# A change to a kernel

A Trainium2 kernel in raw Bass. Each change is traced through the code before it is run; then its result is given, and at the end why.

## The inputs

From the reference program:

~~~python
D_MODEL = 2048
BATCH = 1
SEQ = 256
DEPTH = 1
HEAD_DIM = 128
N_HEADS_DSA = 8
N_HEADS_MOBA = 8
KV_LATENT = 256
IDX_HEADS = 16
IDX_DIM = 64
DSA_TOPK_MAX = 256
MOBA_BLOCK = 256
MOBA_TOPK_MAX = 3
N_MEM = 256
N_HEADS_MEM = 4
D_FF = -(-8 * D_MODEL // (3 * 256)) * 256
ATTN_Q_BLOCK = 128
MOBA_Q_BLOCK = 64
DSA_WIDTH = N_HEADS_DSA * HEAD_DIM
MOBA_WIDTH = N_HEADS_MOBA * HEAD_DIM
MEM_WIDTH = N_HEADS_MEM * HEAD_DIM
SPLIT_SIZES = (DSA_WIDTH, KV_LATENT, IDX_HEADS * IDX_DIM, IDX_DIM, IDX_HEADS,
               MOBA_WIDTH, MOBA_WIDTH, MOBA_WIDTH, D_MODEL, D_MODEL)
IN_WIDTH = sum(SPLIT_SIZES)
ALPHA = (2.0 * DEPTH) ** 0.25
BETA = (8.0 * DEPTH) ** -0.25
LN_EPS = 1e-5
D_MIX = D_MODEL
D_FOURIER = D_MIX // 2
N_FOURIER_GROUPS = 4
FOURIER_GROUP = D_FOURIER // N_FOURIER_GROUPS
D_MLSTM = D_MIX - D_FOURIER
N_MLSTM_HEADS = 4
HEAD_V = D_MLSTM // N_MLSTM_HEADS
HEAD_QK = HEAD_V // 2
D_QK = N_MLSTM_HEADS * HEAD_QK
N_GATES = 4 * N_MLSTM_HEADS
CHUNK = 64
def setup_inputs(seed=0):
    out = dict(first_inputs(seed))
    for name, value in second_inputs(seed + 1).items():
        if name != "x":
            out[name + "_2"] = value
    return out
def setup_inputs(seed=0):
    import zlib
    import numpy as np
    out = dict(_drawn_inputs(seed))
    spreads = {}
    factors = {'b_gate': 8.0,
     'kv_norm_g': 8.0,
     'idx_k_norm_g': 8.0,
     'idx_k_norm_b': 8.0,
     'norm1_w_2': 8.0,
     'mlstm_norm_w_2': 28.144,
     'norm2_w_2': 8.0,
     'b_conv_2': 8.0,
     'norm_f_w_2': 7.681}
    for name, (base, spread) in spreads.items():
        noise = np.random.default_rng([zlib.crc32(name.encode()), seed]).standard_normal(out[name].shape)
        drawn = base * np.exp(spread * noise) if base else spread * noise
        out[name] = __import__('jax').numpy.asarray(drawn.astype(out[name].dtype))
    for name, factor in factors.items():
        out[name] = (out[name] * factor).astype(out[name].dtype)
    return out
~~~

## The kernel

This version passes the check below. Parts that the changes do not touch are left out, as marked.

~~~python
from contextlib import ExitStack
import numpy as np
import concourse.bass as bass
from concourse import mybir
F32 = mybir.dt.float32
F32R = mybir.dt.float32r
BF16 = mybir.dt.bfloat16
I32 = mybir.dt.int32
ALU = mybir.AluOpType
ACT = mybir.ActivationFunctionType
AX_X = mybir.AxisListType.X
P = 128
S = 256
T = S // P
D = 2048
KT = D // P
HD = 128
HEADS = 8
HEADS_MEM = 4
# ... lines 20 to 28 left out
ADA = 6 * D // P
# ... lines 30 to 62 left out
AT, G = starts(TILES)
CH, _ = starts(CHUNKS)
SRC, _ = starts(WIDE)
# ... lines 66 to 73 left out
        self.eng, self.sem, self.n, self.i, self.per = eng, sem, 0, None, 0
# ... lines 75 to 86 left out
def two_blocks(nc, x, xt, memt, stream, w_ada, cols, ln_cols, rows, ln_g, ln_b, norm_f, c_row, gate_bias, dft, out, max_store, gate_store):
    with ExitStack() as ctx:
        def sem(name):
            return ctx.enter_context(nc.semaphore(name))
        place = [16512]
        def sb(name, shape, dt=F32, offset=None):
            here = place[0] if offset is None else offset
            if offset is None:
                size = int(np.prod(shape[1:])) * (2 if dt == BF16 else 4)
                place[0] += -(-size // 32) * 32
            return nc.alloc_sbuf_tensor_at(name, shape, dt, offset=here)
        raw = [sb(f"raw{s}", [P, D]) for s in range(4)]
        whi = sb("whi", [P, 4, 1024], F32R)
        wlo = sb("wlo", [P, 4, 1024], F32R)
        at_shi = place[0]
# ... lines 102 to 107 left out
        res = sb("res", [P, T, D])
        col = sb("col", [P, NCOL])
        scale_col = sb("scale_col", [P, KT])
        small = sb("small", [P, 128])
        at_pool = place[0] + SHIFT + (at_shi - place[0]) % 1024
        at_pool2 = at_pool + 49152
# ... lines 114 to 119 stand in the diff
        beta = sb("beta", [P, D], F32, at_xlo + 8192)
        def behind(name, blocks, at, dt=F32R):
            lead = (32 - BEHIND) // 4
# ... lines 123 to 127 left out
        vall = sb("vall", [P, T, D], F32, at_pool + 32768)
        xT = sb("xT", [P, KT, S], F32, at_pool + 32768)
        mhi = behind("mhi", KT, at_pool)
        mlo = behind("mlo", KT, at_pool + 16384)
        mem_part = sb("mem_part", [P, KT // 2, S], F32, at_xhi + 8192)
# ... lines 133 to 158 left out
        vm = sb("vm", [P, T, HEADS_MEM * HD])
# ... lines 160 to 172 left out
        mod = sb("mod", [P, ADA])
# ... lines 174 to 188 left out
        xn = sb("xn", [P, T, D], F32, at_pool)
# ... lines 190 to 218 left out
        ps = ctx.enter_context(nc.psum_tensor("ps", [P, 8, 512], F32))
# ... lines 220 to 253 left out
        hi_ready = sem("hi_ready")
        lo_ready = sem("lo_ready")
        weights_used = sem("weights_used")
        pair_read = [sem(f"pair_read{p}") for p in range(2)]
# ... lines 258 to 260 left out
        mhi_ready = sem("mhi_ready")
        mlo_ready = sem("mlo_ready")
# ... lines 263 to 291 left out
        chunk_ready = [sem(f"chunk_ready{t}") for t in range(T)]
        scale_ready = sem("scale_ready")
# ... lines 294 to 296 left out
        mem_scaled = sem("mem_scaled")
        mem_rows_ready = sem("mem_rows_ready")
        res_ready = sem("res_ready")
# ... lines 300 to 305 stand in the diff
        ck_squared = sem("ck_squared")
        ck_ready = sem("ck_ready")
        kn_ready = sem("kn_ready")
# ... lines 309 to 372 left out
        def through(g, half=2):
            return 2 * g + half
        def pair(c):
            return ps[:, 2 * (c % 2):2 * (c % 2) + 2, :].rearrange("p b n -> p (b n)")
        def reads(c):
            return c // 2 + 1
# ... lines 379 to 382 left out
        def _(sp):
            def tokens_in(b, blocks):
                sp.dma_start(xT[:, 2 * b:2 * b + 2 * blocks], xt[:, 2 * b:2 * b + 2 * blocks]).then_inc(xT_landed[b], 16)
            def first_half_in(g):
                sp.dma_start(raw[g][:, 0:D // 2], stream[g, :, 0:D // 2]).then_inc(first_half_landed[g], 16)
            def second_half_in(g):
                sp.dma_start(raw[g][:, D // 2:D], stream[g, :, D // 2:D]).then_inc(raw_landed[g], 16)
# ... lines 390 to 399 left out
            sp.dma_start(raw[3][:], stream[3]).then_inc(raw_landed[3], 16)
            with sp.Fori(0, G // 4 - 1) as i:
                for s in range(4):
                    sp.wait_ge(lo_ready, at(2 * s + 2, i, 8))
                    sp.dma_start(raw[s][:], stream[at(s + 4, i, 4)]).then_inc(raw_landed[s], 16)
            for g in range(G // 4 * 4, G):
                sp.wait_ge(lo_ready, 2 * (g - 4) + 2)
                sp.dma_start(raw[g % 4][:], stream[g]).then_inc(raw_landed[g % 4], 16)
            def write(t, k):
                sp.dma_start(out[t * P:(t + 1) * P, cut(k)], xn[:, t, cut(k)]).then_inc(out_landed, 16)
# ... lines 410 to 423 left out
        def _(pool):
# ... lines 425 to 446 left out
            def ada_turns(n0, turns, per):
                with pool.Fori(0, turns) as i:
                    for s in range(per):
                        pool.wait_ge(ada_used, at(n0 + s - 1, i, per))
                        pool.wait_ge(built, 10)
# ... lines 452 to 457 stand in the diff
            ada_turns(first + 2, up_turns, 2)
            pool.wait_ge(ln_landed, 64)
            for t in range(T):
                for k in range(4):
                    ada_turns(first + 2 + 2 * (up_turns + 4 * t + k), 1, 2)
                    pool.tensor_tensor(res[:, t, cut(k)], res[:, t, cut(k)], gamma_mem[:, cut(k)], ALU.mult).then_inc(mem_scaled, 1)
                    pool.wait_ge(mem_scaled, 4 * t + k + 1)
# ... lines 465 to 470 stand in the diff
            pool.memset(tri[:], 1.0).then_inc(built, 1)
            pool.memset(lv[:, :, :, DV:DV + 2], 1.0).then_inc(built, 1)
# ... lines 473 to 492 left out
            pool.wait_ge(weights_used, through(AT["out2"] - 1))
# ... lines 494 to 498 left out
            for k in range(2):
                pool.wait_ge(added, 8 * 3 + k + 1)
                pool.tensor_tensor(xn[:, 0, cut(k)], res[:, 0, cut(k)], gamma[:, cut(k)], ALU.mult).then_inc(first_weighted, 1)
        @block.scalar
        def _(act):
            order = Order(act, act_order)
            act.dma_start(raw[0][:, 0:D // 2], stream[0, :, 0:D // 2]).then_inc(first_half_landed[0], 16)
            def params_in_place():
                act.wait_ge(consts_landed, 32)
            def upper(g, i=None, per=0, halves=(0, 1), slot_of=None):
                if g >= G:
                    return
                for half in halves:
# ... lines 512 to 516 left out
                    if slot_of is not None:
                        act.wait_ge(weights_used, 2 * slot_of + half + 1)
                    elif h >= 4:
                        act.wait_ge(weights_used, at(h - 3, i, 2 * per))
                    act.activation(whi[:, h % 4], raw[g % 4][:, 1024 * half:1024 * half + 1024], ACT.Copy)\
                       .then_inc(hi_ready, 1)
            def x_first_upper(b):
                if b in xT_landed:
                    act.wait_ge(xT_landed[b], 16)
                act.activation(blocks_of(xhi, 1, b), xT[:, 2 * b:2 * b + 2], ACT.Copy).then_inc(xhi_ready, 1)
# ... lines 527 to 531 left out
            def x_upper_scaled(n, b, scale, shift):
                if b % 2 == 0:
# ... lines 534 to 536 left out
                    for f in range(2):
                        k = 2 * b + f
                        order.mark(act.activation(modulated[:, 0, S * f:S * f + S], ps[:, 4 + b % 4, S * f:S * f + S], ACT.Identity,
                                                  bias=shift[:, k:k + 1], scale=scale[:, k:k + 1]))
# ... lines 541 to 543 left out
                act.activation(blocks_of(xhi, n, b), modulated[:, b % 2].rearrange("p (k t) -> p k t", k=2), ACT.Copy)\
                   .then_inc(xhi_ready, 1)
            def edge_square(e, t, k):
# ... lines 547 to 549 left out
                act.activation(ps[:, 4 * t + k], res[:, t, cut(k)], ACT.Square, bias=shift_of(t) if e < 2 else 0.0,
                               accum_out=square_sums(t, k, 1)).then_inc(edge_sq, 1)
            def edge_squares(e, t, k0=0, k1=4):
                for k in range(k0, k1):
                    edge_square(e, t, k)
            def normed_squares(t):
                for k in range(4):
                    act.wait_ge(normed[t], k + 1)
                    act.activation(ps[:, 4 * t + k], res[:, t, cut(k)], ACT.Square, accum_out=square_sums(t, k, 1))\
                       .then_inc(edge_sq, 1)
            def centred_rows():
                act.wait_ge(offset_ready, 1)
# ... lines 562 to 570 stand in the diff
                act.activation(root_of(t), spread(t), ACT.Sqrt, scale=4.0).then_inc(edge_root, 1)
            def second_upper_of_next(g):
                act.wait_ge(weights_used, 2 * (g - 4) + 5)
                act.activation(whi[:, (2 * g + 1) % 4], raw[g % 4][:, 1024:2048], ACT.Copy).then_inc(hi_ready, 1)
            def first_uppers(n, scale, shift):
                def scaled(dst, k, bank):
                    return act.activation(dst, ps[:, bank, 0:S], ACT.Identity, bias=shift[:, k:k + 1], scale=scale[:, k:k + 1])
                act.wait_ge(first_T, n - 2)
                scaled(block_of(xhi, n, 0), 0, 4).then_inc(first_hi, 1)
                act.wait_ge(xT_done, 8 * (n - 2) + 1)
                scaled(block_of(xhi, n, 1), 1, 6).then_inc(xhi_ready, 1)
                act.wait_ge(xT_done, 8 * (n - 2) + 2)
                order.mark(scaled(modulated[:, 1, 0:S], 2, 5))
                scaled(modulated[:, 1, S:2 * S], 3, 7).then_inc(odd_modulated, 1)
                order.wait()
                act.wait_ge(odd_modulated, 4 * (n - 3) + 1)
                act.activation(blocks_of(xhi, n, 1), modulated[:, 1].rearrange("p (k t) -> p k t", k=2), ACT.Copy)\
                   .then_inc(xhi_ready, 1)
            def upper_of_next(g):
                upper(g, halves=(0,), slot_of=g - 4)
            def second_squares(e, g):
                edge_squares(e, 1, 0, 2)
                upper_of_next(g)
# ... lines 594 to 601 stand in the diff
                    upper(g + (b + 2) // 2, halves=(b % 2,))
            def read_out(c, g, dst, func=ACT.Copy, half=2, i=None, per=0):
                act.wait_ge(weights_used, at(through(g, half), i, 2 * per))
                if i is not None:
                    params_in_place()
                act.activation(dst, pair(c), func).then_inc(pair_read[c % 2], 1)
            def read_out_rows(c, g, dst, func=ACT.Copy, half=2):
                act.wait_ge(weights_used, through(g, half))
                act.activation(dst, ps[:, 2 * (c % 2):2 * (c % 2) + 2, :], func).then_inc(pair_read[c % 2], 1)
            def tiles4(tensor, k0):
                return tensor[:, k0:k0 + 4].rearrange("p k t -> p (k t)")
            g0 = AT["latent"]
            def first_tile_upper(k):
                return act.activation(whi[:, 0, FEW * k:FEW * k + FEW], raw[0][:, FEW * k:FEW * k + FEW], ACT.Copy)
# ... lines 616 to 620 left out
            first_tile_upper(2).then_inc(hi_ready, 1)
            upper(g0, halves=(1,))
# ... lines 623 to 635 left out
            act.wait_ge(pair_read[CH["latent"] % 2], reads(CH["latent"]))
# ... lines 637 to 643 left out
            act.activation(ckhi[:].rearrange("p c t -> p (c t)"), ps[:, 4], ACT.Copy).then_inc(ckhi_ready, 1)
            act.wait_ge(small_T, 2)
            act.activation(kiT[:], ps[:, 5, 0:S], ACT.Copy).then_inc(ki_ready, 1)
# ... lines 647 to 654 left out
            for n in range(8):
                g = AT["v_moba"] + n
                upper(g + 1)
                for h in (2 * n, 2 * n + 1):
# ... lines 659 to 661 left out
                    act.activation(idx_r[:, h % 2], ps[:, 4 + h % 4], ACT.Relu, scale=IDX_DIM ** -0.5).then_inc(idx_relu, 1)
# ... lines 663 to 681 left out
            for head in range(HEADS):
                g, q = g0 + 2 * head, head % 4
                for j in range(2):
                    act.activation(qs[:, j], qk[:, 8 * j + head], ACT.Copy).then_inc(qv_ready, 1)
# ... lines 686 to 694 left out
                for j in range(2):
                    act.wait_ge(att_T, 2 * head + j + 1)
                    act.activation(att_pT[:, j], ps[:, 6 + j, 0:384], ACT.Copy).then_inc(att_pT_ready, 1)
# ... lines 698 to 701 left out
            def gate(n, src, c, i):
                act.wait_ge(pair_read[c % 2], at(reads(c), i, 3))
# ... lines 704 to 709 left out
            with act.Fori(0, 2) as i:
                for unit in range(2):
                    g, c = g0 + 8 * unit, c0 + 3 * unit
                    gate(0, lambda m: gate_a[:, at(4 * unit + m, i, 8)], c - 3, i).then_inc(sig_ready, 1)
                    for s in range(8):
                        upper(g + s + 1, i, 16)
                        if s == 5:
                            act.wait_ge(weights_used, at(through(g + s), i, 32))
                            gate(1, lambda m: pair(c + 1)[:, S * m:S * m + S], c - 1, i).then_inc(pair_read[(c + 1) % 2], 1)
            def wide_start(name, n_ln=None, gamma=gamma, beta=beta):
                act.wait_ge(weights_used, through(AT[name] - 1))
# ... lines 721 to 726 left out
            def first_turn(src, hi=shi):
                for s in range(4):
                    act.activation(hi[:, s], src[:, s], ACT.Copy).then_inc(shi_ready, 1)
            def later_turns(name, src, n0, turns, hi=shi):
                g0 = AT[name] + 4 * n0
                def turn(i):
                    for s in range(4):
                        act.activation(hi[:, s], src[:, at(4 * n0 + s, i, 4)], ACT.Copy).then_inc(shi_ready, 1)
# ... lines 735 to 740 left out
            def more_upper(name, s, halves=(0, 1)):
                g = AT[name] + SIZE[name] - 4 + s
                act.wait_ge(raw_landed[g % 4], 16 * (g // 4 + 1))
                for half in halves:
                    act.activation(more_hi[name][:, 2 * (s - 1) + half], raw[g % 4][:, 1024 * half:1024 * half + 1024], ACT.Copy)\
                       .then_inc(hi_ready, 1)
# ... lines 747 to 749 left out
            def last_turn(name, src, n0, hi=shi):
                last = AT[name] + SIZE[name] - 1
                def source(s):
                    act.activation(hi[:, s], src[:, 4 * n0 + s], ACT.Copy).then_inc(shi_ready, 1)
# ... lines 754 to 757 left out
                def half_of_last(half):
                    act.wait_ge(raw_landed[last % 4], 16 * (last // 4 + 1))
                    act.wait_ge(weights_used, 2 * (last - 4) + half + 1)
# ... lines 761 to 769 left out
                act.wait_ge(weights_used, through(last - 4))
                source(3)
                half_of_more(1, 1).then_inc(hi_ready, 2)
                half_of_more(2, 1).then_inc(hi_ready, 2)
                half_of_last(1).then_inc(hi_ready, 2)
            def squares(src, counts, centred, rows=(0, 1), dst=None):
                for t in rows:
                    act.wait_ge(mean_ready if centred else res_ready, counts[t])
                    bias = misc(2 + t) if centred else 0.0
                    act.activation(ps[:, 4 * t:4 * t + 4].rearrange("p b n -> p (b n)") if dst is None else dst[:], src[:, t],
                                   ACT.Square, bias=bias, accum_out=misc(4 + t)).then_inc(sq_ready, 1)
# ... lines 781 to 785 left out
            act.wait_ge(weights_used, through(AT["out1"] - 1))
            def mem_request(part):
                act.dma_start(mem_part[:], memt[:, 8 * part:8 * part + 8]).then_inc(mem_landed, 16)
            def mem_upper(part):
                act.wait_ge(mem_landed, 16 * part + 16)
                for q in range(2):
                    k = 8 * part + 4 * q
                    act.activation(mhi[:, k:k + 4], mem_part[:, 4 * q:4 * q + 4], ACT.Copy).then_inc(mhi_ready, 1)
# ... lines 794 to 798 left out
            act.dma_start(res[:], x.rearrange("(t p) d -> p t d", p=P)).then_inc(x_landed, 16)
            later_turns("out1", merged, 2, 1)
            act.wait_ge(mlo_ready, 2)
            mem_request(1)
# ... lines 803 to 809 stand in the diff
            upper(g0 + 2)
            upper(g0 + 3)
            g0 = AT["q_mem"]
# ... lines 813 to 815 left out
            read_out(CH["k_mem"], g0 - 1, tiles4(kmT, 0))
# ... lines 817 to 819 left out
            g0 = AT["v_mem"]
            upper(g0 + 1)
            for h in range(HEADS_MEM):
                act.wait_ge(m_max, h + 1)
                for t in range(T):
                    act.activation(mem_p[:, h, S * t:S * t + S], ps[:, 4 + h, S * t:S * t + S], ACT.Exp, bias=misc(8 + 2 * h + t),
                                   scale=HD ** -0.5, accum_out=misc(24 + 2 * h + t)).then_inc(m_exp, 1)
            upper(g0 + 2)
            upper(g0 + 3)
            spare = 2 * (CH["q_mem"] % 2)
            for h in range(HEADS_MEM):
                act.wait_ge(m_T, h + 1)
# ... lines 832 to 838 stand in the diff
            for h in range(HEADS_MEM):
                act.wait_ge(m_o, h + 1)
                act.activation(shi[:, h], ps[:, 4 + h, 0:S], ACT.Copy).then_inc(shi_ready, 1)
# ... lines 842 to 846 left out
            edge_squares(0, 0)
# ... lines 848 to 852 left out
            first_chunk(3, g0, ln_col, ln_col[:, KT:2 * KT])
            def up_first(g, i=None):
                act.wait_ge(weights_used, at(through(g), i, 16))
                act.wait_ge(pair_read[(c0 + 1) % 2], at(reads(c0 - 1) + (g - g0) // 8, i, 1))
                act.activation(silu[:], pair(c0), ACT.Silu).then_inc(pair_read[c0 % 2], 1)
# ... lines 858 to 871 left out
            act.wait_ge(pair_read[(c0 + 1) % 2], reads(c0 + 2 * FC - 1))
# ... lines 873 to 877 left out
            g0 = AT["lstm_q"]
            edge_squares(1, 0)
            root(0, 3)
# ... lines 881 to 895 stand in the diff
            for g in range(g0, g0 + 4):
                upper(g + 1)
                if g == g0 + 1:
                    act.wait_ge(g_abs, 1)
                    act.activation(g_e[:], g_e[:], ACT.Exp, scale=-1.0).then_inc(g_exp, 1)
# ... lines 901 to 904 left out
            for n in range(8):
                upper(g0 + n + 1)
                if n % 4 == 3:
                    c = CH["lstm_v"] + n // 4
                    act.wait_ge(weights_used, through(g0 + n))
                    if n == 3:
                        act.wait_ge(built, 12)
                    for t in range(T):
                        ins = act.activation(lv[:, t, 2 * (n // 4):2 * (n // 4) + 2, 0:DV],
                                             ps[:, 2 * (c % 2) + t].rearrange("p (h v) -> p h v", h=2), ACT.Copy)
                    ins.then_inc(pair_read[c % 2], 1)
            act.wait_ge(g_stab, 1)
            act.activation(g_m[:], g_m[:], ACT.Exp, scale=-1.0).then_inc(g_floor, 1)
# ... lines 918 to 923 left out
            for n in range(4):
# ... lines 925 to 933 left out
                act.activation(le[:], lx[:], ACT.Exp, scale=-1.0).then_inc(l_e, 1)
                if n < 2:
                    read_out(c, g0 + 3, tiles4(so, 4 * n), ACT.Sigmoid)
                else:
                    act.wait_ge(weights_used, through(g0 + 3))
                    if n == 3:
                        act.wait_ge(pair_read[CH["fourier"] % 2], reads(CH["fourier"]))
                    act.activation(uf_late[:], ps[:, 2 * (c % 2) + 1], ACT.Copy).then_inc(uf_copied, 1)
# ... lines 942 to 944 left out
            for h in range(4):
# ... lines 946 to 948 left out
                act.activation(fa_late[:, h % 2], ps[:, bank_of(h), S:2 * S], ACT.Copy).then_inc(f_copied, 1)
                if h == 2:
                    l_squared(LH - 1)
            for h in range(4):
                act.wait_ge(f_second, h + 1)
                act.activation(fy[:, h], ps[:, bank_of(h)], ACT.Copy).then_inc(f_read, 1)
                ends = ps[:, bank_of(h), 0:2 * P + 2].rearrange("p (f k) -> p f k", f=2)[:, :, P // 2:P + 1:P // 2]
                act.activation(mixT[:, 8 + 2 * h:10 + 2 * h, 0:P + 1:P], ends, ACT.Copy).then_inc(f_read, 1)
# ... lines 957 to 971 left out
            def middle_tap(q, i):
                act.wait_ge(weights_used, at(through(g0 + 4 * q + 3), i, 16))
# ... lines 974 to 982 left out
            def silu_of_first(i):
                act.wait_ge(pair_read[c0 % 2], at(reads(c0), i, 1))
# ... lines 985 to 1012 left out
            def first_row_out(k):
                act.wait_ge(first_weighted, k + 1)
                act.activation(xn[:, 0, cut(k)], xn[:, 0, cut(k)], ACT.Copy, scale=scale_of(0)).then_inc(act_out_ready, 1)
            edge_squares(3, 0)
            root(0, 9)
            act.wait_ge(scale_ready, 9)
# ... lines 1019 to 1026 left out
            act.wait_ge(scale_ready, 10)
            for k in range(2, 4):
                act.activation(xn[:, 1, cut(k)], xn[:, 1, cut(k)], ACT.Copy, scale=scale_of(1)).then_inc(act_out_ready, 1)
        @block.vector
        def _(dve):
            order = Order(dve, dve_order)
            def rest(g, i=None, per=0, halves=(0, 1)):
                if g >= G:
                    return
                for half in halves:
                    h = 2 * g + half
                    dve.wait_ge(hi_ready, at(h + 1, i, 2 * per))
                    dve.tensor_tensor(wlo[:, h % 4], raw[g % 4][:, 1024 * half:1024 * half + 1024], whi[:, h % 4].bitcast(F32),
                                      ALU.subtract).then_inc(lo_ready, 1)
# ... lines 1041 to 1063 left out
            def first_chunk(n, g, scale, shift):
                def scaled(k, bank):
                    order.mark(dve.tensor_scalar(modulated[:, 0, S * k:S * k + S], ps[:, bank, 0:S], scale[:, k:k + 1],
                                                 shift[:, k:k + 1], ALU.mult, ALU.add))
                    order.wait()
                dve.wait_ge(first_hi, n - 2)
                scaled(0, 4)
                dve.tensor_tensor(block_of(xlo, n, 0), modulated[:, 0, 0:S], block_of(xhi, n, 0).bitcast(F32), ALU.subtract)\
                   .then_inc(first_lo, 1)
                dve.wait_ge(xhi_ready, 8 * (n - 1) + 1)
                scaled(1, 6)
                dve.tensor_tensor(block_of(xlo, n, 1), modulated[:, 0, S:2 * S], block_of(xhi, n, 1).bitcast(F32), ALU.subtract)\
                   .then_inc(xlo_ready, 1)
                rest(g, halves=(1,))
                x_rest_scaled(n, 1)
                rest(g + 1, halves=(0,))
                for b in range(2, 8):
                    if b % 2 == 1:
                        x_odd_scaled(n, b, scale, shift)
                    x_rest_scaled(n, b)
                    rest(g + (b + 1) // 2, halves=((b + 1) % 2,))
                rest(g + 4, halves=(1,))
# ... lines 1086 to 1255 left out
            def later_turns(name, src, n0, turns, ada0=None, hi=shi, lo=slo):
                g0, k0 = AT[name] + 4 * n0, SRC[name] + 4 * n0
                def turn(i):
                    for s in range(4):
                        dve.wait_ge(shi_ready, at(k0 + s + 1, i, 4))
# ... lines 1261 to 1270 left out
            def more_rest(name, s, halves=(0, 1)):
                g = AT[name] + SIZE[name] - 4 + s
                for half in halves:
                    b = 2 * (s - 1) + half
                    dve.wait_ge(hi_ready, 2 * g + half + 1)
                    dve.tensor_tensor(more_lo[:, b], raw[g % 4][:, 1024 * half:1024 * half + 1024], more_hi[name][:, b].bitcast(F32),
                                      ALU.subtract).then_inc(lo_ready, 1)
            def last_turn(name, src, n0, hi=shi, lo=slo):
                last = AT[name] + SIZE[name] - 1
                turns_before = 3 * ("down1", "out2", "down2").index(name)
                def source(s):
                    dve.wait_ge(shi_ready, SRC[name] + 4 * n0 + s + 1)
                    dve.tensor_tensor(lo[:, s], src[:, 4 * n0 + s], hi[:, s].bitcast(F32), ALU.subtract).then_inc(slo_ready, 1)
# ... lines 1284 to 1301 left out
                dve.wait_ge(hi_ready, through(last - 2))
                half_of_more(1, 1).then_inc(lo_ready, 2)
                dve.wait_ge(hi_ready, through(last - 1))
                half_of_more(2, 1).then_inc(lo_ready, 2)
                dve.wait_ge(hi_ready, through(last))
                half_of_last(1).then_inc(lo_ready, 2)
            for unit in range(4):
                g, c = AT["gates"] + 8 * unit, CH["gates"] + 3 * unit
                for s in range(8):
                    rest(g + s + 1)
                    if s == 1:
                        dve.wait_ge(weights_used, through(g + s))
                        dve.wait_ge(sig_ready, unit + 1)
                        dve.tensor_tensor(gated_a[:], pair(c), sig[:, 0], ALU.mult).then_inc(pair_read[c % 2], 1)
                    if s == 7:
                        if unit == 3:
                            first_turn("out1", merged)
                        dve.wait_ge(weights_used, through(g + s))
                        dve.wait_ge(pair_read[(c + 1) % 2], reads(c + 1))
                        dve.tensor_tensor(gated_b[:], pair(c + 2), sig[:, 1], ALU.mult).then_inc(pair_read[c % 2], 1)
                        dve.wait_ge(pair_read[c % 2], reads(c + 2))
                        dve.tensor_tensor(merged[:, 4 * unit:4 * unit + 4].rearrange("p k t -> p (k t)"), gated_a[:],
                                          gated_b[:], ALU.add).then_inc(merged_ready, 1)
            def add_rows(g):
                for t in range(T):
                    if t == 0:
                        dve.wait_ge(first_rows_done, 4)
                    else:
                        dve.wait_ge(weights_used, through(g))
# ... lines 1331 to 1334 left out
                    dve.tensor_scalar(misc(2 + t), misc(t), -1.0 / D, None, ALU.mult).then_inc(mean_ready, 1)
            def norm_rows(job, beside):
                dve.wait_ge(ln_landed, 32)
                for t in range(T):
                    dve.wait_ge(sq_ready, t + 1)
                    dve.tensor_scalar(var(job + t), misc(4 + t), 1.0 / D, LN_EPS, ALU.mult, ALU.add).then_inc(var_ready, 1)
# ... lines 1341 to 1348 left out
            def bank_ready(e, t, k, g):
                if (t, k) == (1, 3):
                    dve.wait_ge(weights_used, through(g))
                else:
                    dve.wait_ge(bank_done, 7 * e + 4 * t + k + 1)
            def add_bank(e, t, k, g):
                bank_ready(e, t, k, g)
                dve.scalar_tensor_tensor(out=res[:, t, cut(k)], in0=res[:, t, cut(k)], scalar=ALPHA, in1=ps[:, 4 * t + k],
                                         op0=ALU.mult, op1=ALU.add, accum_out=sums(t, k, 1)).then_inc(added, 1)
                if k == 0:
                    dve.wait_ge(added, 8 * e + 4 * t + 1)
                    dve.tensor_scalar(shift_of(t), sums(t, 0, 1), -4.0 / D, None, ALU.mult).then_inc(shift_ready, 1)
                if k == 2:
                    dve.wait_ge(added, 8 * e + 4 * t + 3)
                    order.mark(dve.tensor_reduce(scratch(t), sums(t, 0, 3), AX_X, ALU.add))
# ... lines 1364 to 1372 left out
            def off_centre(t):
                order.mark(dve.tensor_tensor(scratch(t, 1), shift_of(t), minus_mean(t), ALU.subtract))
                order.wait()
                order.mark(dve.tensor_scalar(correction(t), scratch(t, 1), scratch(t, 1), -LN_EPS, ALU.mult, ALU.add))
                order.wait()
            def centred_variance(t, squared):
# ... lines 1379 to 1381 left out
                order.mark(dve.scalar_tensor_tensor(out=scratch(t, 3), in0=scratch(t, 2), scalar=-1.0 / D, in1=correction(t),
# ... lines 1383 to 1385 left out
                dve.scalar_tensor_tensor(out=spread(t), in0=square_sums(t, 3, 1), scalar=1.0 / D, in1=scratch(t, 3), op0=ALU.mult,
                                         op1=ALU.subtract).then_inc(edge_var, 1)
            def mean_square(t, squared):
                dve.wait_ge(edge_sq, squared - 1)
                order.mark(dve.tensor_reduce(scratch(t, 2), square_sums(t, 0, 3), AX_X, ALU.add))
                order.wait()
                order.mark(dve.tensor_scalar(scratch(t, 3), scratch(t, 2), 1.0 / D, RMS_EPS, ALU.mult, ALU.add))
                order.wait()
# ... lines 1394 to 1400 stand in the diff
                order.mark(dve.reciprocal(scratch(t, 5), root_of(t)))
                order.wait()
                order.mark(dve.scalar_tensor_tensor(out=scratch(t, 6), in0=scratch(t, 7), scalar=scratch(t, 5), in1=scratch(t, 5),
                                                    op0=ALU.mult, op1=ALU.mult))
# ... lines 1405 to 1411 stand in the diff
                bank_ready(e, t, k, g)
                dve.tensor_tensor(xn[:, t, cut(k)], ps[:, 4 * t + k], gate_row[:, cut(k)], ALU.mult).then_inc(gated_ready, 1)
            def add_gated(e, t, k):
                dve.wait_ge(gated_ready, 8 * (e - 2) + 4 * t + k + 1)
                dve.tensor_tensor(res[:, t, cut(k)], res[:, t, cut(k)], xn[:, t, cut(k)], ALU.add).then_inc(added, 1)
            def first_gated(e, g, gate_row):
                for k in range(4):
                    gated(e, 0, k, g, gate_row)
# ... lines 1420 to 1422 left out
            def second_gated(e, k, g, gate_row):
                gated(e, 1, k, g, gate_row)
                add_gated(e, 1, k)
# ... lines 1426 to 1443 stand in the diff
            rest(g0 + 1)
            norm_rows(2, g0 + 2)
            g0 = AT["q_mem"]
# ... lines 1447 to 1452 left out
            g0 = AT["v_mem"]
# ... lines 1454 to 1460 left out
            for h in range(HEADS_MEM):
# ... lines 1462 to 1464 left out
                for t in range(T):
                    dve.tensor_scalar(mem_p[:, h, S * t:S * t + S], mem_p[:, h, S * t:S * t + S], misc(24 + 2 * h + t), None,
                                      ALU.mult).then_inc(m_p, 1)
# ... lines 1468 to 1473 stand in the diff
                dve.tensor_tensor(slo[:, h], ps[:, 4 + h, 0:S], shi[:, h].bitcast(F32), ALU.subtract).then_inc(slo_ready, 1)
            more_rest("o_mem", 1, (1,))
# ... lines 1476 to 1478 left out
            def centre(k):
                dve.tensor_scalar(res[:, 1, cut(k)], res[:, 1, cut(k)], minus_mean(1), scale_of(1), ALU.add, ALU.mult)\
                   .then_inc(chunk_ready[1], 1)
            add_banks(0, 0, g0 - 1)
            mean(0, 0)
            off_centre(0)
            centred_variance(0, 4)
            scale_from_root(0, 1)
            offset_from_scale(0)
            add_bank(0, 1, 0, g0 - 1)
            add_bank(0, 1, 1, g0 - 1)
            rest(g0, halves=(0,))
            add_bank(0, 1, 2, g0 - 1)
            add_bank(0, 1, 3, g0 - 1)
            mean(0, 1)
            off_centre(1)
# ... lines 1495 to 1500 left out
            def up_tiles(it, i=None):
                g, c = g0 + 8 * it, c0 + 2 * it
                for s in range(4 if it == 0 else 0, 8):
# ... lines 1504 to 1506 left out
                    if s == 7:
                        if it == FC - 1:
                            first_turn("down1", hid, dhi, dlo[0])
                        dve.wait_ge(weights_used, at(through(g + s), i, 16))
                        dve.wait_ge(pair_read[c % 2], at(reads(c), i, 1))
                        dve.tensor_tensor(hid[:, bass.ds(at(4 * it, i, 4), 4)].rearrange("p k t -> p (k t)"), pair(c + 1), silu[:],
                                          ALU.mult).then_inc(pair_read[(c + 1) % 2], 1)
# ... lines 1514 to 1530 left out
            def scaled_rows():
                for k in range(4):
                    dve.tensor_scalar(xn[:, 1, cut(k)], res[:, 1, cut(k)], scale_of(1), None, ALU.mult).then_inc(chunk_ready[1], 1)
            def widen(t, k, squared):
                dve.wait_ge(edge_sq, squared)
                order.mark(dve.scalar_tensor_tensor(out=res[:, t, cut(k)], in0=res[:, t, cut(k)], scalar=minus_mean(t),
                                                    in1=gamma[:, cut(k)], op0=ALU.add, op1=ALU.mult))
            def normalise(t):
                order.wait()
                for k in range(4):
                    dve.scalar_tensor_tensor(out=res[:, t, cut(k)], in0=res[:, t, cut(k)], scalar=scale_of(t), in1=beta[:, cut(k)],
# ... lines 1542 to 1544 left out
            for k in range(4):
                widen(0, k, 8 + k + 1)
            off_centre(0)
            centred_variance(0, 12)
            add_bank(1, 1, 0, g0 - 1)
# ... lines 1550 to 1573 stand in the diff
            dve.wait_ge(late_landed, 32)
            c = CH["lstm_gates"]
            for d in range(2):
# ... lines 1577 to 1579 left out
            ins.then_inc(pair_read[c % 2], 1)
            dve.wait_ge(pair_read[c % 2], reads(c))
# ... lines 1582 to 1589 left out
            order.mark(dve.scalar_tensor_tensor(out=g_fo[:], in0=g_fo[:], scalar=0.0, in1=g_e[:], op0=ALU.min, op1=ALU.subtract))
# ... lines 1591 to 1645 left out
            def head_gated(h):
                c = CH["lstm_o"] + h // 2
                dve.wait_ge(pair_read[c % 2], reads(c))
# ... lines 1649 to 1654 left out
            def halves_of_tokens(n):
# ... lines 1656 to 1659 left out
                dve.tensor_tensor(uf[:, 1, 512 * n:512 * n + 512], early, uf_late[:], ALU.subtract)                   .then_inc(pair_read[c % 2], 1)
            def halves_of_width(h):
# ... lines 1662 to 1664 left out
                dve.tensor_tensor(fa[h][:, 1], early, fa_late[:, h % 2], ALU.subtract).then_inc(f_halved, 1)
# ... lines 1666 to 1800 left out
        def _(pe):
# ... lines 1802 to 1817 left out
            def first_chunk(n, name, src, squared, waiting):
                def blocks_beside(half):
                    if half + 2 < 8:
                        transposed_block(n, src, half + 2)
                pe.wait_ge(edge_sq, squared)
                keep_busy(waiting)
                transposed_block(n, src, 0)
                transposed_block(n, src, 1)
                keep_busy(1)
                chunk(AT[name], CH[name], "T", tokens(n), fresh=n, beside=blocks_beside)
# ... lines 1828 to 1942 left out
            def last_four(name, g, k, left):
# ... lines 1944 to 1969 left out
                def first_rows_by_halves():
                    turns_before = 3 * ("down1", "out2", "down2").index(name)
                    for s in range(4):
                        pe.wait_ge(slo_ready, k + s + 1)
                        if s == 0:
                            pe.wait_ge(lo_ready, 2 * g + 1)
# ... lines 1976 to 1987 left out
                    for n in (2, 3):
                        for s in range(4):
                            if n == 2:
                                pe.wait_ge(lo_ready, through(g + s))
# ... lines 1992 to 1998 left out
                for n in range(4):
                    for s in range(4):
                        for m, (a, w) in enumerate(sources_and_weights(s, n // 2)):
                            ins = step(1, s, n, a, w, m)
                            if (n, s, m) == (2, 0, 0):
                                ins.then_inc(weights_used, 1)
                        if n == 3 or (n == 1 and s < 3):
                            ins.then_inc(weights_used, 1)
                        elif s == 3:
                            ins.then_inc(bank_done, 1)
            def wide(name, turns, left=(shi, slo), reads_of=(), rows_first=False):
                g0, k0 = AT[name], SRC[name]
# ... lines 2011 to 2046 left out
            for s in range(8):
                if s % 4 == 0:
                    bank_pair(c + s // 4)
                pe.wait_ge(pair_read[(CH["q_idx"] + s // 4) % 2], reads(CH["q_idx"] + s // 4))
# ... lines 2051 to 2107 left out
            with pe.Fori(0, 2) as i:
                for unit in range(2):
                    g, c = g0 + 8 * unit, c0 + 3 * unit
                    chunk(g, c, "T", blocks_in(ohi, olo), 2, 0, i, 16, 3, beside=heads_beside)
                    chunk(g + 2, c + 1, "T", tokens(1), i=i, per=16, chunks=3)
# ... lines 2113 to 2118 stand in the diff
                        if b >= 4:
                            pe.wait_ge(xlo_ready, 8 + b - 3)
                        for f in range(2):
                            k = 2 * b + f
                            for t in range(T):
                                ins = pe.transpose(ps[:, 4 + b % 4, S * f + P * t:S * f + P * t + P], res[:, t, P * k:P * k + P],
                                                   ident[:])
                        ins.then_inc(xT_done, 1)
            def scores_beside(half):
                if half == 0:
                    pe.wait_ge(pair_read[CH["q_mem"] % 2], reads(CH["q_mem"]))
# ... lines 2130 to 2134 left out
                if half in (4, 6):
                    for h in (0, 1) if half == 4 else (2, 3):
# ... lines 2137 to 2139 left out
                        for k in range(2):
                            for t in range(T):
                                ins = pe.transpose(ps[:, spare + h % 2, S * k + P * t:S * k + P * t + P],
# ... lines 2143 to 2155 stand in the diff
                                    start=k == 0, stop=k == 1, skip_group_check=True)
                ins.then_inc(m_o, 1)
            wide("o_mem", 1)
            first_chunk(3, "up1", res, 4, 13)
            chunk(AT["up1"] + 4, CH["up1"] + 1, "T", tokens(3))
            with pe.Fori(0, FC - 1) as i:
# ... lines 2162 to 2168 stand in the diff
                product(g, half, c, "T", tokens(4), 8 * half, 8, P, half == 0, half == 1)
            chunk(AT["lstm_k"], CH["lstm_k"], "T", tokens(4))
            chunk(AT["lstm_v"], CH["lstm_v"], "N", tokens(4))
            chunk(AT["lstm_v"] + 4, CH["lstm_v"] + 1, "N", tokens(4))
            def gate_columns():
# ... lines 2174 to 2179 left out
                for n, first in enumerate((2 * KT, 5 * KT)):
                    ins = pe.transpose(ps[0:KT, 6, P + P * n:P + P * n + P], mod[:, first:first + KT], ident[:])
# ... lines 2182 to 2219 left out
            def f_tokens(h):
                c = CH["fourier"] + h // 2
                pe.wait_ge(pair_read[c % 2], reads(c))
# ... lines 2223 to 2351 left out
~~~

## The check

Each version is built for the chip and then run in the instruction-level simulator with its race detector on. The run must end, and the outputs must be finite and agree with the reference within bounds. A version can fail by a data race, a semaphore race, a deadlock, NaN or inf, wrong values, a read of memory that it has not written, or a refusal by the build. The simulator fills memory that was never written with NaN and refuses most reads of bytes that still belong to an earlier tile.

## Change 1, to the kernel above

~~~diff
--- before.py
+++ after.py
@@ -114,6 +114,7 @@
         shi = sb("shi", [P, 4, S], F32R, at_shi)
         slo = sb("slo", [P, 4, S], F32R, at_shi + 4096)
         gate_row = sb("gate_row", [P, D], F32, at_xhi + 8192)
+        square_dump = sb("square_dump", [P, D], F32, at_shi)
         gamma_mem = sb("gamma_mem", [P, D], F32, at_xhi)
         beta_mem = sb("beta_mem", [P, D], F32, at_xhi + 8192)
         gamma = sb("gamma", [P, D], F32, at_xlo)
@@ -300,6 +301,8 @@
         mod_ready = sem("mod_ready")
         odd_modulated = sem("odd_modulated")
         first_T = sem("first_T")
+        first_vm = sem("first_vm")
+        second_vm = sem("second_vm")
         first_hi = sem("first_hi")
         first_lo = sem("first_lo")
         first_rows_done = sem("first_rows_done")
@@ -452,6 +455,10 @@
                         pool.dma_start(ada[s % 2][:], w_ada[at(n0 + s, i, per)]).then_inc(ada_landed[s % 2], 16)
             first = 4 * ADA_OUT
             ada_turns(2, first // 2, 2)
+            for q in range(2):
+                pool.wait_ge(mhi_ready, q + 3)
+                pool.tensor_tensor(mlo[:, 8 + 4 * q:12 + 4 * q], mem_part[:, 4 * q:4 * q + 4], mhi[:, 8 + 4 * q:12 + 4 * q].bitcast(F32),
+                                   ALU.subtract).then_inc(mlo_ready, 1)
             power(2, 1)
             power(3, 1)
             up_turns = FC * ADA_UP // 2 + 1
@@ -465,6 +472,11 @@
                     pool.tensor_tensor(res[:, t, cut(k)], res[:, t, cut(k)], beta_mem[:, cut(k)], ALU.add).then_inc(mem_rows_ready, 1)
             ada_turns(first + 2 + 2 * (up_turns + 8), (ADA - first - 2) // 2 - up_turns - 8, 2)
             pool.wait_ge(ada_used, ADA)
+            g0 = AT["lstm_q"]
+            pool.wait_ge(hi_ready, 2 * g0 + 1)
+            pool.wait_ge(lo_ready, 2 * g0)
+            pool.tensor_tensor(wlo[:, 2 * g0 % 4], raw[g0 % 4][:, 0:1024], whi[:, 2 * g0 % 4].bitcast(F32), ALU.subtract).then_inc(lo_ready, 1)
+            pool.wait_ge(chunk_ready[1], 8)
             pool.wait_ge(weights_used, through(AT["lstm_q"] - 1))
             pool.dma_start(dftc[:], dft).then_inc(late_landed, 16)
             pool.dma_start(gbias[:], gate_bias).then_inc(late_landed, 16)
@@ -562,9 +574,9 @@
                 for k in range(4):
                     act.activation(res[:, 0, cut(k)], res[:, 0, cut(k)], ACT.Identity, bias=offset_of(0), scale=scale_of(0))\
                        .then_inc(chunk_ready[0], 1)
-            def scaled_rows(count):
+            def scaled_rows(count, k0=0, k1=4):
                 act.wait_ge(scale_ready, count)
-                for k in range(4):
+                for k in range(k0, k1):
                     act.activation(xn[:, 0, cut(k)], res[:, 0, cut(k)], ACT.Copy, scale=scale_of(0)).then_inc(chunk_ready[0], 1)
             def root(t, count):
                 act.wait_ge(edge_var, count)
@@ -594,8 +606,10 @@
                 edge_squares(e, 1, 2, 3)
                 second_upper_of_next(g)
                 edge_squares(e, 1, 3, 4)
-            def first_chunk(n, g, scale, shift):
+            def first_chunk(n, g, scale, shift, late_rows=False):
                 first_uppers(n, scale, shift)
+                if late_rows:
+                    scaled_rows(5, 2, 4)
                 upper(g + 1)
                 for b in range(2, 8):
                     x_upper_scaled(n, b, scale, shift)
@@ -803,7 +817,8 @@
             wide_start("out1", 0)
             later_turns("out1", merged, 3, 1)
             mem_upper(1)
-            squares(res, (1, 2), True, (0,), gate_row)
+            act.wait_ge(weights_used, through(AT["k_mem"] - 1))
+            squares(res, (1, 2), True, (0,), square_dump)
             g0 = AT["k_mem"]
             upper(g0 + 1)
             squares(res, (1, 2), True, (1,))
@@ -832,7 +847,10 @@
                 act.activation(mem_pT[:, h], ps[:, spare + h % 2], ACT.Copy).then_inc(m_pT, 1)
                 if h == 1:
                     upper(g0 + 4)
-            read_out_rows(CH["v_mem"], g0 + 3, vm[:])
+            act.wait_ge(weights_used, through(g0 + 3))
+            c = CH["v_mem"]
+            act.activation(vm[:, 0, 0:S], ps[:, 2 * (c % 2), 0:S], ACT.Copy).then_inc(first_vm, 1)
+            act.activation(vm[:, 0, S:2 * S], ps[:, 2 * (c % 2), S:2 * S], ACT.Copy).then_inc(pair_read[c % 2], 1)
             wide_start("o_mem")
             act.dma_start(ln_col[:], ln_cols).then_inc(ln_cols_landed, 16)
             more_upper("o_mem", 1, (0,))
@@ -881,15 +899,16 @@
             upper_of_next(g0)
             edge_squares(1, 1, 0, 1)
             normed_squares(0)
+            edge_squares(1, 1, 1, 3)
             root(0, 4)
-            edge_squares(1, 1, 1, 4)
+            edge_squares(1, 1, 3, 4)
             second_upper_of_next(g0)
             root(1, 5)
-            scaled_rows(4)
             normed_squares(1)
             root(1, 6)
             act.wait_ge(mod_ready, 1)
-            first_chunk(4, g0, scale_col, mod)
+            scaled_rows(5, 0, 2)
+            first_chunk(4, g0, scale_col, mod, late_rows=True)
             read_out(CH["lstm_q"], g0 + 3, tiles4(lq, 0))
             g0 = AT["lstm_k"]
             upper(g0)
@@ -1394,7 +1413,7 @@
                 dve.wait_ge(edge_sq, squared)
                 dve.scalar_tensor_tensor(out=spread(t), in0=square_sums(t, 3, 1), scalar=1.0 / D, in1=scratch(t, 3), op0=ALU.mult,
                                          op1=ALU.add).then_inc(edge_var, 1)
-            def scale_from_root(t, count):
+            def scale_from_root(t, count, scaled=None):
                 dve.wait_ge(edge_var, count)
                 order.mark(dve.tensor_scalar(scratch(t, 7), spread(t), -4.0, None, ALU.mult))
                 dve.wait_ge(edge_root, count)
@@ -1405,7 +1424,7 @@
                 order.wait()
                 dve.scalar_tensor_tensor(out=scale_of(t), in0=scratch(t, 6), scalar=3.0, in1=scratch(t, 5), op0=ALU.add,
                                          op1=ALU.mult).then_inc(scale_ready, 1)
-                dve.wait_ge(scale_ready, count)
+                dve.wait_ge(scale_ready, count if scaled is None else scaled)
             def offset_from_scale(t):
                 dve.tensor_tensor(offset_of(t), minus_mean(t), scale_of(t), ALU.mult).then_inc(offset_ready, 1)
             def gated(e, t, k, g, gate_row):
@@ -1426,18 +1445,17 @@
             def scales(first, norm):
                 dve.scalar_tensor_tensor(out=scale_col[:], in0=mod[:, first:first + KT], scalar=1.0,
                                          in1=col[:, COL[norm]:COL[norm] + KT], op0=ALU.add, op1=ALU.mult).then_inc(mod_ready, 1)
-            def mem_rest(part):
+            def mem_rest():
                 for q in range(2):
-                    k = 8 * part + 4 * q
-                    dve.wait_ge(mhi_ready, 2 * part + q + 1)
-                    dve.tensor_tensor(mlo[:, k:k + 4], mem_part[:, 4 * q:4 * q + 4], mhi[:, k:k + 4].bitcast(F32), ALU.subtract)\
+                    k = 4 * q
+                    dve.wait_ge(mhi_ready, q + 1)
+                    dve.tensor_tensor(mlo[:, k:k + 4], mem_part[:, k:k + 4], mhi[:, k:k + 4].bitcast(F32), ALU.subtract)\
                        .then_inc(mlo_ready, 1)
             rests_of_first_turn("out1", 0)
             later_turns("out1", merged, 1, 1, 0)
-            mem_rest(0)
+            mem_rest()
             later_turns("out1", merged, 2, 1, 0)
             later_turns("out1", merged, 3, 1, 0)
-            mem_rest(1)
             dve.wait_ge(x_landed, 16)
             g0 = AT["k_mem"]
             add_rows(g0 - 1)
@@ -1468,6 +1486,10 @@
                 if h == 1:
                     rest(g0 + 3)
             rest(g0 + 4)
+            dve.wait_ge(weights_used, through(g0 + 3))
+            c = CH["v_mem"]
+            for d in range(2):
+                dve.tensor_copy(vm[:, 1, S * d:S * d + S], ps[:, 2 * (c % 2) + 1, S * d:S * d + S]).then_inc(second_vm, 1)
             more_rest("o_mem", 1, (0,))
             for h in range(HEADS_MEM):
                 dve.wait_ge(shi_ready, SRC["o_mem"] + h + 1)
@@ -1550,24 +1572,24 @@
             scale_from_root(0, 3)
             normalise(0)
             add_bank(1, 1, 1, g0 - 1)
+            add_bank(1, 1, 2, g0 - 1)
             mean_square(0, 17)
-            scale_from_root(0, 4)
-            add_bank(1, 1, 2, g0 - 1)
             add_bank(1, 1, 3, g0 - 1)
             mean(1, 1)
             widen(1, 0, 13)
+            off_centre(1)
             widen(1, 1, 18)
-            off_centre(1)
             centred_variance(1, 20)
-            widen(1, 2, 20)
-            scale_from_root(1, 5)
+            widen(1, 2, 19)
+            scale_from_root(1, 5, 4)
             widen(1, 3, 20)
             normalise(1)
-            rest(g0, halves=(0,))
+            scale_from_root(0, 4, 5)
             mean_square(1, 24)
             scale_from_root(1, 6)
             scaled_rows()
             dve.wait_ge(mod_ready, 1)
+            dve.wait_ge(lo_ready, 2 * g0 + 1)
             first_chunk(4, g0, scale_col, mod)
             rest(AT["lstm_gates"] + 1)
             dve.wait_ge(weights_used, through(AT["lstm_gates"]))
@@ -2113,6 +2135,8 @@
                     chunk(g + 6, c + 2, "T", blocks_in(ohi, olo), 2, 8, i, 16, 3)
             wide("out1", 4, reads_of=(c0 + 10, c0 + 11))
             def queries_beside(half):
+                if half == 3:
+                    pe.wait_ge(mlo_ready, 4)
                 if half in (6, 7):
                     pe.wait_ge(res_ready, 3)
                     for b in range(4 * half - 24, 4 * half - 20):
@@ -2143,13 +2167,17 @@
                                                    mem_p[:, h, S * t + P * k:S * t + P * k + P], ident[:])
                         ins.then_inc(m_T, 1)
             pe.wait_ge(mean_ready, 1)
-            pe.wait_ge(mlo_ready, 4)
+            pe.wait_ge(mlo_ready, 2)
             chunk(AT["k_mem"], CH["k_mem"], "T", blocks_in(mhi, mlo), beside=queries_beside)
             chunk(AT["q_mem"], CH["q_mem"], "T", tokens(2), fresh=2)
             spare = 2 * (CH["q_mem"] % 2)
             chunk(AT["v_mem"], CH["v_mem"], "N", blocks_in(mhi, mlo), beside=scores_beside)
-            pe.wait_ge(pair_read[CH["v_mem"] % 2], reads(CH["v_mem"]))
+            pe.wait_ge(first_vm, 1)
+            pe.wait_ge(second_vm, 1)
             for h in range(HEADS_MEM):
+                if h == 2:
+                    pe.wait_ge(pair_read[CH["v_mem"] % 2], reads(CH["v_mem"]))
+                    pe.wait_ge(second_vm, 2)
                 pe.wait_ge(m_pT, h + 1)
                 for k in range(2):
                     ins = pe.matmul(ps[:, 4 + h, 0:S], vm[:, k, HD * h:HD * h + HD], mem_pT[:, h, S * k:S * k + S],
@@ -2162,7 +2190,7 @@
                 for q in range(2):
                     chunk(AT["up1"] + 8 + 4 * q, CH["up1"] + 2 + q, "T", tokens(3), i=i, per=8, chunks=1)
             wide("down1", FC, (dhi, dlo[0]), (CH["up1"] + 2 * FC - 2, CH["up1"] + 2 * FC - 1))
-            first_chunk(4, "lstm_q", xn, 17, 51)
+            first_chunk(4, "lstm_q", xn, 17, 46)
             g, c = AT["lstm_gates"], CH["lstm_gates"]
             bank_pair(c)
             for half in range(2):
~~~

### Trace

1. The diff, in order.
- `square_dump` [P, 2048] F32 at `at_shi`, 8192 bytes, covering `shi` and `slo`.
- New semaphores `first_vm`, `second_vm`.
- GpSimd takes the second half of `mlo` (reads `mem_part`, `mhi`; increments `mlo_ready`).
- GpSimd takes the first low half of `lstm_q` (slot `2 * g0 % 4` of `wlo`, `lo_ready`) and gains a wait `chunk_ready[1]` 8.
- ScalarE: `scaled_rows(count, k0, k1)`, `late_rows`, the squares dumped to `square_dump` after a `weights_used` wait, the `vm` read split, the squares and roots of edge 1 reordered.
- VectorE: `scaled` count, `mem_rest` reduced, two copies into `vm[:, 1]`, edge 1 reordered, `rest(g0, halves=(0,))` gone, a `lo_ready` wait.
- TensorE: `mlo_ready` 2 then 4 at half 3, split `vm` waits, 46 idle products.

2. `square_dump`. `shi` is 4·256·4 = 4096 bytes and `slo` the next 4096, so the dump fills exactly both. Is any reader left? `act.wait_ge(weights_used, through(AT["k_mem"] - 1))` demands every group of out1, and `later_turns("out1", merged, 3, 1)` was its last source turn. TensorE has thus read both buffers. The next `shi` write is ScalarE's own at `m_o`, and `slo` follows `shi_ready`. Could out1 need this ScalarE point to finish? All of its source turns are issued earlier. No cycle shows.

3. Does the dump's move matter for `mem_part`? `gate_row` and `mem_part` both start at `at_xhi + 8192`, and `mem_part` is 8·256·4 = 8192 bytes. GpSimd now reads it with no VectorE order before the squares, so the old target would have been overwritten. The new target lies elsewhere. The next visible writer of those bytes is the second half of `xhi` for n = 2, which should follow the transposes in `queries_beside`, halves 6 and 7 (the ScalarE lines are left out). TensorE waits `mlo_ready` 4 at half 3, before those transposes, so GpSimd's read is behind them.

4. `mlo_ready` has two incrementers. VectorE brings 1 and 2. ScalarE waits `mlo_ready` 2 before `mem_request(1)`; the data lands, `mem_upper(1)` gives `mhi_ready` 3 and 4, and only then GpSimd increments to 3 and 4. Ordered. Its operands are all SBUF, so the GpSimd bar on PSUM is not touched. A half carries 1024 weight columns, two blocks of 512, so half 4 is the first to use block 8. `beside(3)` comes before half 4 whether it is called ahead of or after half 3's products.

5. Can GpSimd reach that place? `ada_turns(2, first // 2, 2)` issues indices 2 to first + 1; the last wait is `ada_used` ≥ first = 4·ADA_OUT. The four out1 turns on VectorE are what should reach this; their bodies are left out. VectorE does not wait for `mlo_ready` in there, so k_mem's half 3 does not close a loop.

6. `vm`. Heads 0 and 1 read columns 0 to 255 of both rows; `first_vm` 1 and `second_vm` 1 cover columns 0:256 of row 0 and row 1. Heads 2 and 3 wait `pair_read` and `second_vm` 2. ScalarE reads bank 2·(c%2) and VectorE the next one, so there is no shared bank. `pair_read` no longer speaks for the VectorE bank: does a later bank user miss it? TensorE itself waits `second_vm` 2 at h = 2, ahead of `wide("o_mem", 1)`. The transposes of `mem_p` use the q_mem pair, and `m_o` uses banks 4 to 7. VectorE's copies stand after `rest(g0 + 4)`, whose upper is issued at h == 1 before the ScalarE read. No wait circles.

7. `lo_ready` at lstm_q. GpSimd waits `hi_ready` 2g0+1 and `lo_ready` 2g0, then adds one. VectorE's next printed increment, in `first_chunk`, is behind `dve.wait_ge(lo_ready, 2 * g0 + 1)`. The increments have one order. Slot reuse: `upper_of_next(g0)` waits `weights_used` 2(g0−4)+1, the previous user of slot 2g0%4, and GpSimd inherits this through `hi_ready`. The earlier `wlo` write is covered by `lo_ready` 2g0. `raw[g0 % 4]` is reloaded only at `lo_ready` 2g0+2.

8. `chunk_ready[1]` reaches 8? `centre` gives four (its calls are partly left out) and VectorE's `scaled_rows()` four. That comes before VectorE waits for the GpSimd half, and the GpSimd half is issued before this wait. So it closes both ways.

9. Counts of edge 1. `edge_sq`: row 0 gives 9–12, row 1 k=0 gives 13, normed row 0 gives 14–17, k=1,2 give 18 and 19, k=3 gives 20, normed row 1 gives 21–24. VectorE issues `add_bank` 1 and 2 before `mean_square(0, 17)`, so squares 18 and 19 can run before `root(0, 4)`. `edge_var` 4 comes from `mean_square(0)`, 5 from `centred_variance(1, 20)`. Square 20 needs `add_bank` 3, which follows `mean_square` with no wait on `root`. `widen(1, 2, 19)` follows the square of k=2.

10. `scale_ready`: three so far; row 1 makes 4 with `scale_from_root(1, 5, 4)`, row 0 makes 5 with `scale_from_root(0, 4, 5)`, row 1 again 6. `normalise(1)` comes after 4 and uses row 1. ScalarE's `scaled_rows(5, …)` reads row 0's final scale. Row 0's earlier scale was consumed by `normalise(0)` on VectorE, whose results fed squares 14–17, so the overwrite is safe. `spread(0)` and `root_of(0)` have no writer in between.

11. Late rows. Cuts 0 and 1 hold blocks 0 to 3, each block being 256 columns. `first_uppers` needs blocks 0 and 1; then cuts 2 and 3 are written; TensorE needs block 4 at `blocks_beside(2)`. If `transposed_block` waited for all four cuts, ScalarE and TensorE would lock, but its waits are left out. The per-cut increments of `chunk_ready` and the name fit a per-cut wait. On banks: normed row 1 squares write banks 4 to 7 and now end before row 0's scaled rows begin, so transposes into bank 4 are further behind than earlier. `edge_sq` 17 still covers banks 0 to 3 for the idle products.

12. `mod_ready` is waited by ScalarE before the rows now. VectorE waits for it without any printed `scales` between, so it is set earlier on VectorE, and no new dependence arises.

13. Weighing: no printed line gives a race or a cycle. The riskiest access is GpSimd's read of `mem_part`, closed by `pe.wait_ge(mlo_ready, 4)` at half 3; the residual doubt is the unseen `transposed_block` wait, which would mean a deadlock. The forecast is that the version passes.

Verdict before the run: it passes the check (chance of passing: 81 in 100).

### Result

The version passed the check. It also gave the right result on a Trainium2 chip.

## Why change 1 passed

A near version failed with a semaphore race:

~~~text
SemaphoreRace: DVE (I-4939) increments semaphore 110:lo_ready from 515 to 516 and is not ordered after PE (I-11234)'s wait for it >= 515, which can be met by Pool (I-491) (incremented it to 515) and also by this update: on hardware the wait may pass after either.
~~~

From that version to this one:

~~~diff
--- before.py
+++ after.py
@@ -1590,4 +1590,5 @@
             scaled_rows()
             dve.wait_ge(mod_ready, 1)
+            dve.wait_ge(lo_ready, 2 * g0 + 1)
             first_chunk(4, g0, scale_col, mod)
             rest(AT["lstm_gates"] + 1)
~~~

The place that broke in the near version is the split of `lo_ready` at `lstm_q`. GpSimd now makes the first low half and increments `lo_ready` once, and VectorE loses its own `rest(g0, halves=(0,))`. VectorE's next printed increments come from `first_chunk`, starting with `rest(g, halves=(1,))`, which waits only on `hi_ready`.

The line `dve.wait_ge(lo_ready, 2 * g0 + 1)` before `first_chunk(4, g0, scale_col, mod)` puts GpSimd's increment ahead of every later VectorE one.

The near version differs by that line alone. Its message has Pool (I-491) reaching 515 and DVE (I-4939) going from 515 to 516, while PE (I-11234) waits for 515 or more. If 515 is `2 * g0 + 1`, as the wait suggests, g0 is 257. Without the line, VectorE's second half could supply the count while GpSimd's `wlo` slot is unfinished, so TensorE could read it early; that outcome on a chip is not run. Before the change, VectorE made both halves in one queue, which fixed the order.

The rule comes from the message: a wait must not be satisfiable by either of two unordered increments.

The trace in hindsight. The forecast was right. Step 7 decides it: it names the two incrementers of `lo_ready` and closes them with the wait that the near version lacks. Step 13 ranks the `mem_part` read as riskiest, while the near run puts the fragile place at `lo_ready`.

Recounted and holding: the 8192-byte overlays, `edge_sq` 9 to 24, `scale_ready` 4 to 6, block 8 at half 4.

Steps 5, 8, 11 and 12 rest in part on left-out lines: the out1 turn bodies, calls of `centre`, the wait in `transposed_block`, the call of `scales`. The pass settles step 11's open doubt: the split rows do not deadlock.

To carry over. When part of a counted sequence of increments moves to another engine, check that the next increment is ordered after the moved one, as by a wait for it, or after the consumer's wait; otherwise a consumer's wait can be met by the wrong producer.
